# Two attention layers with adaptive normalisation, ordered by a build-time planner

A Trainium2 kernel in Tile, and a series of changes to it. Each change is traced through the code, then its result is given.

Every instruction or group of matmuls is first recorded as a `Node` in `Plan`, where `node` derives `deps` and `order` from masks of 32-element column blocks. `settle` then simulates five engines and hands the slots of each tag to planned tiles in creation order, and `emit` issues the nodes sorted by planned start. There each planned SBUF or PSUM tile is mapped to a home, a real tile of tag `{tag}_{place}` with `bufs=1`, which is replaced when the dtype at that place changes. Weights arrive by DMA in `raw` or `ktile(F32)` tiles; the split ones become high and low F32R parts that `mm3` multiplies into PSUM. Tile adds the semaphores for the emitted order.

## The inputs

The reference program's inputs, by name, type and shape:

~~~text
x: float32 [1, 256, 2048]
c: float32 [1, 2048]
ctx: float32 [1, 256, 2048]
c_ctx: float32 [2048]
norm_g: float32 [2, 2048]
ada_w: float32 [2, 2048, 6144]
ada_b: float32 [2, 6144]
swa_w_in: float32 [1, 2048, 5120]
swa_q_g: float32 [1, 128]
swa_k_g: float32 [1, 128]
swa_sink: float32 [1, 16]
swa_w_out: float32 [1, 2048, 2048]
mla_w_in: float32 [1, 2048, 2880]
mla_qa_g: float32 [1, 512]
mla_kva_g: float32 [1, 256]
mla_w_qb: float32 [1, 512, 3072]
mla_w_kvb: float32 [1, 256, 4096]
mla_qn_nope_g: float32 [1, 128]
mla_qn_pe_g: float32 [1, 64]
mla_kn_nope_g: float32 [1, 128]
mla_kn_pe_g: float32 [1, 64]
mla_w_out: float32 [1, 2048, 2048]
hyena_w_in: float32 [0, 2048, 8192]
hyena_conv_w: float32 [0, 3, 6144]
hyena_conv_b: float32 [0, 6144]
hyena_f_w1: float32 [0, 33, 64]
hyena_f_b1: float32 [0, 64]
hyena_f_w2: float32 [0, 64, 64]
hyena_f_b2: float32 [0, 64]
hyena_f_freq: float32 [0, 2, 64]
hyena_f_w3: float32 [0, 64, 8192]
hyena_skip: float32 [0, 2, 2048]
hyena_w_out: float32 [0, 2048, 2048]
diff_w_in: float32 [0, 2048, 8192]
diff_q_g: float32 [0, 128]
diff_k_g: float32 [0, 128]
diff_lq1: float32 [0, 128]
diff_lk1: float32 [0, 128]
diff_lq2: float32 [0, 128]
diff_lk2: float32 [0, 128]
diff_subln_g: float32 [0, 256]
diff_w_out: float32 [0, 2048, 2048]
~~~

## The kernel

This version passes the check below. Parts that the changes do not touch are left out, as marked.

~~~python
import heapq
import numpy as np
from contextlib import ExitStack
import concourse.bacc as bacc
import concourse.bass as bass
import concourse.tile as tile
from concourse import mybir
from concourse.bass_utils import run_bass_kernel_spmd
from concourse._compat import with_exitstack
F32 = mybir.dt.float32
F32R = mybir.dt.float32r
BF16 = mybir.dt.bfloat16
AF = mybir.ActivationFunctionType
ALU = mybir.AluOpType
AX = mybir.AxisListType.X
PSUM = bass.MemoryType.PSUM
P = 128
KT = 16
D = 2048
NX = 256
NT = 512
HQ = 16
EPS = 1e-6
GROUPS = [(0, 1), (1, 2), (3, 3), (6, 4), (10, 6)]
BATCHES = [(0, 1), (1, 1), (2, 1), (3, 1), (4, 2), (6, 2), (8, 2), (10, 4), (14, 2)]
EARLY = 3
POOL = 0.0
G0CUT = 13
FIRST = 6
EARLY1 = 3
SIDE = [0.85, 0.9, 0.8, 0.95, 1.0]
AHEAD_DMA, AHEAD_SPLIT, AHEAD_K = 0, 1, 6
LAT_T1, LAT_M1, LAT_ADA = 6.072, 6.867, 1.15
POOLA = [0.0] * 5
SLACK = 0
LAT_TQ = 2.061
FRAC = [0.32, 0.64, 0.82, 1.0]
G1, G1CUT = 0.9, 29
XONLY = 9
WB = 3
NORM0, NORM1 = 0, 0.95
LAT_PREP, LAT_T, LAT_M, LAT_KV, LAT_Q = 11.613, 7.0, 3.5, 12.878, 11.691
PAIR, PAIR_LAST, PER_M, PER_ML = 36.4, 23.522, 15.054, 13.26
class View:
    __slots__ = ("t", "ops", "idx", "parts", "dtype")
    def __init__(self, t, ops, idx, parts, dtype):
        self.t, self.ops, self.idx, self.parts, self.dtype = t, ops, idx, parts, dtype
    @property
    def shape(self):
        return (self.parts,) + self.idx.shape
    def _with(self, op, idx, parts=None, dtype=None):
        return View(self.t, self.ops + (op,), idx, parts or self.parts, dtype or self.dtype)
    def __getitem__(self, key):
        key = key if isinstance(key, tuple) else (key,)
        lo, hi, _ = key[0].indices(self.parts)
        return self._with(("get", key), self.idx[key[1:]], hi - lo)
    def rearrange(self, pattern, **sizes):
        left, right = [_axes(x) for x in pattern.split("->")]
        assert left[0] == ["p"] and right[0] == ["p"]
        dims = []
        for n, group in zip(self.idx.shape, left[1:]):
            known = 1
            for x in group:
                known *= sizes.get(x, 1)
            for x in group:
                dims.append((x, sizes.get(x, n // known)))
        names = [x for x, _ in dims]
        order = [names.index(x) for group in right[1:] for x in group]
        idx = self.idx.reshape([n for _, n in dims]).transpose(order)
        size = dict(dims)
        shape = [int(np.prod([size[x] for x in group])) for group in right[1:]]
        return self._with(("re", pattern, sizes), idx.reshape(shape))
    def unsqueeze(self, d):
        return self._with(("un", d), np.expand_dims(self.idx, d - 1))
    def to_broadcast(self, shape):
        return self._with(("bc", list(shape)), np.broadcast_to(self.idx, shape[1:]))
    def bitcast(self, dt):
        return self._with(("bit", dt), self.idx, dtype=dt)
    def mask(self):
        m = 0
        for b in np.unique(self.idx.ravel() >> 5):
            m |= 1 << int(b)
        return m
    def real(self):
        x = self.t.real
        for op in self.ops:
            if op[0] == "get":
                x = x[op[1]]
            elif op[0] == "re":
# ... lines 90 to 97 left out
def _axes(text):
    out, inside = [], None
    for w in text.replace("(", " ( ").replace(")", " ) ").split():
        if w == "(":
            inside = []
        elif w == ")":
            out.append(inside)
            inside = None
        elif inside is not None:
            inside.append(w)
        else:
            out.append([w])
    return out
class ToBe:
    def __init__(self, pool, shape, dt, tag, bufs, name, space):
        self.pool, self.shape, self.dt, self.tag = pool, shape, dt, tag
        self.bufs, self.name, self.space = bufs, name, space
        self.real = None
        self.writes, self.reads = [], []
        self.users = 0
        self.slot = None
        self.done = 0.0
class Node:
    __slots__ = ("eng", "emit", "occ", "lat", "key", "n", "deps", "outs", "left", "ready", "start",
                 "end", "news", "tiles", "alt", "need", "order")
    def __init__(self, eng, emit, occ, lat, key, n):
        self.eng, self.emit, self.occ, self.lat, self.key, self.n = eng, emit, occ, lat, key, n
        self.deps, self.order, self.outs, self.news = [], [], [], []
        self.ready, self.start, self.end, self.alt = 0.0, None, None, None
SEM = 100.0
DMA_LAT, DMA_RATE = 2000.0, 320.0
class Plan:
    def __init__(self, tc):
        self.tc, self.nc = tc, tc.nc
        self.nodes, self.tags = [], {}
        self.clock, self.lead_us = [0.0], 0.0
    def pool(self, real, bufs, space="SB"):
        plan = self
        class Pool:
            def tile(_, shape, dt, tag=None, name=None, bufs_=None, bufs=bufs):
                t = ToBe(real, list(shape), dt, tag, bufs, name, space)
                plan.tags.setdefault((space, tag), []).append(t)
                idx = np.arange(int(np.prod(shape[1:]))).reshape(shape[1:])
                return View(t, (), idx, shape[0], dt)
        return Pool()
    def dram(self, shape, dt, name):
        t = ToBe(None, list(shape), dt, None, 0, name, bass.MemoryType.DRAM)
        return View(t, (), np.arange(int(np.prod(shape[1:]))).reshape(shape[1:]), shape[0], dt)
    def lead(self, us):
        plan = self
# ... lines 148 to 153 left out
    def engine(self, name):
        plan = self
        real = {"PE": self.nc.tensor, "DVE": self.nc.vector, "ACT": self.nc.scalar,
                "POOL": self.nc.gpsimd, "SP": self.nc.sync}[name]
        class Engine:
            def __getattr__(_, op):
                def call(*args, **kw):
                    plan.add(name, real, op, args, kw)
                return call
        return Engine()
    def add(self, eng, real, op, args, kw):
        outs = [args[0]] + ([kw["accum_out"]] if "accum_out" in kw else [])
        ins = [x for x in args[1:] if isinstance(x, View)]
        ins += [v for k, v in kw.items() if isinstance(v, View) and k != "accum_out"]
        if op == "dma_start":
            outs = [x for x in outs if isinstance(x, View)]
        occ, lat = self.cost(eng, op, args, kw, ins)
        def emit():
            r = [x.real() if isinstance(x, View) else x for x in args]
            k = {n: x.real() if isinstance(x, View) else x for n, x in kw.items()}
            getattr(real, op)(*r, **k)
        self.node(eng, emit, occ, lat, outs, ins)
    def group(self, eng, calls, occ, lat):
        real = {"PE": self.nc.tensor}[eng]
        outs, ins = [], []
        for op, args, kw in calls:
            outs.append(args[0])
            ins += [x for x in list(args[1:]) + list(kw.values()) if isinstance(x, View)]
        def emit():
            for op, args, kw in calls:
                getattr(real, op)(*[x.real() if isinstance(x, View) else x for x in args],
                                  **{n: x.real() if isinstance(x, View) else x for n, x in kw.items()})
        self.node(eng, emit, occ, lat, outs, ins)
    def node(self, eng, emit, occ, lat, outs, ins):
        v = Node(eng, emit, occ, lat, self.clock[0] - self.lead_us, len(self.nodes))
        deps, order = set(), set()
        tiles = {}
        for x in ins:
            tiles.setdefault(id(x.t), [x.t, 0, 0])[1] |= x.mask()
        for x in outs:
            tiles.setdefault(id(x.t), [x.t, 0, 0])[2] |= x.mask()
        for t, r, w in tiles.values():
            for m, e in t.writes:
                if m & (r | w):
                    (order if e.eng == eng == "PE" else deps).add(e.n)
            if w:
                for m, e in t.reads:
                    if m & w:
                        (order if e.eng == eng else deps).add(e.n)
                t.writes = [(m & ~w, e) for m, e in t.writes if m & ~w]
                t.reads = [(m & ~w, e) for m, e in t.reads if m & ~w]
                t.writes.append((w, v))
            if r:
                t.reads.append((r, v))
            if w and t.space != bass.MemoryType.DRAM:
                v.news.append(t)
            t.users += 1
        v.deps, v.order = sorted(deps - {v.n}), sorted(order - deps - {v.n})
        v.tiles = [t for t, _, _ in tiles.values()]
        self.nodes.append(v)
    def cost(self, eng, op, args, kw, ins):
        n = 1
        for d in args[0].shape[1:]:
            n *= d
        for x in ins:
            n = max(n, int(np.prod(x.shape[1:]))) if eng != "PE" else n
        psum = any(isinstance(x, View) and x.t.space == bass.MemoryType.PSUM for x in list(args) + ins)
        if eng == "PE":
            if op == "transpose":
                return 109.0, 275.0
            f32 = args[1].dtype == F32 if len(args) > 1 else kw["lhsT"].dtype == F32
            occ = 4 * n / 2.4 + 200 if f32 else max(54.0, 0.428 * n + 8)
            return occ, occ + 165
        if eng == "DVE":
            d = n / 0.96 + 150
            if op == "tensor_scalar" and not psum:
                d = n / 1.92 + 160
            if op in ("memset",):
                d = n / 0.96 + 60
            if op == "reciprocal":
                d = 8 * n / 0.96 + 150
            if any(int(np.prod(x.shape[1:])) == 1 for x in ins) and n > 1:
                d += 60
            return d - 65 + (80 if "accum_out" in kw else 0) * 0, d + (80 if "accum_out" in kw else 0)
        if eng == "ACT":
            d = 165 + 0.833 * n + 60 * sum(int(np.prod(x.shape[1:])) == 1 for x in ins[1:])
            if "accum_out" in kw:
                d += 193
            return d - 50, d
        if eng == "POOL":
            return (700.0, 720.0) if n < 3 else (1010.0, 1030.0)
        b = 4 * n * args[0].shape[0]
        return 60.0, b
    def settle(self):
        nodes = self.nodes
        users = {}
        for v in reversed(nodes):
            for d in v.deps:
                w = nodes[d]
                w.key = min(w.key, v.key - (v.lat if v.eng != "SP" else DMA_LAT) / 1000.0 - 0.04)
        for v in nodes:
            v.outs = []
            for t in v.tiles:
                users[id(t)] = users.get(id(t), 0) + 1
        for v in nodes:
            v.left = len(v.deps) + len(v.order)
            for d in v.deps:
                nodes[d].outs.append((v, True))
            for d in v.order:
                nodes[d].outs.append((v, False))
        engines = ("PE", "DVE", "ACT", "POOL", "SP")
        free = dict.fromkeys(engines, 0.0)
        pipe = [0.0]
        waiting = {e: [] for e in engines}
        able = {e: [] for e in engines}
        parked = {}
        head = dict.fromkeys(self.tags, 0)
        slots = {}
        for tag, tiles in self.tags.items():
            slots[tag] = [(0.0, i, None) for i in range(max(t.bufs for t in tiles))]
        left = users
        def offer(v):
            for t in v.news:
                if t.slot is None:
                    parked.setdefault(id(t), []).append(v)
                    return
            heapq.heappush(waiting[v.eng], (max([v.ready] + [t.slot for t in v.news]), v.n, v))
        def give(tag):
            tiles = self.tags[tag]
            while head[tag] < len(tiles) and slots[tag]:
                t = tiles[head[tag]]
                head[tag] += 1
                if not t.users:
                    continue
                s = min(slots[tag], key=lambda s: (s[2] not in (None, t.dt), s[0], s[1]))
                slots[tag].remove(s)
                t.slot, t.place = s[:2]
                for v in parked.pop(id(t), ()):
                    offer(v)
        for tag in self.tags:
            give(tag)
        for v in nodes:
            if not v.left:
                offer(v)
        out = []
        while len(out) < len(nodes):
            best = None
            for e in engines:
                if able[e]:
                    at = free[e]
                elif waiting[e]:
                    at = max(free[e], waiting[e][0][0])
                else:
                    continue
                if best is None or at < best[0]:
                    best = (at, e)
            if best is None:
                stuck = [v for v in nodes if v.start is None][:6]
                raise AssertionError(("stuck", len(out), [(v.n, v.eng, v.left, [(t.name, t.slot) for t in v.news]) for v in stuck]))
            at, e = best
            while waiting[e] and waiting[e][0][0] <= at:
                _, _, v = heapq.heappop(waiting[e])
                heapq.heappush(able[e], (v.key, v.n, v))
            _, _, v = heapq.heappop(able[e])
            v.start = at
            free[e] = at + v.occ
            if e == "SP":
                begin = max(at + v.occ, pipe[0])
                pipe[0] = begin + v.lat / DMA_RATE
                v.end = pipe[0] + DMA_LAT
            else:
                v.end = at + v.lat
            out.append(v)
            for w, full in v.outs:
                if full:
                    w.ready = max(w.ready, v.end + (SEM if w.eng != e else 25.0))
                else:
                    w.ready = max(w.ready, at + v.occ)
                w.left -= 1
                if not w.left:
                    offer(w)
            for t in v.tiles:
                t.done = max(t.done, v.end if e != "PE" else at + v.occ + 120)
                left[id(t)] -= 1
                if not left[id(t)] and t.space != bass.MemoryType.DRAM:
                    tag = (t.space, t.tag)
                    slots[tag].append((t.done + SEM, t.place, t.dt))
                    give(tag)
        return sorted(out, key=lambda v: (v.start, v.n))
    def emit(self):
        order = self.settle()
        homes = {}
        size = {tag: max(int(np.prod(t.shape[1:])) for t in ts) for tag, ts in self.tags.items()}
        for v in order:
            for t in v.tiles:
                if t.real is None:
                    if t.space == bass.MemoryType.DRAM:
                        t.real = self.tc.dram_tile(t.shape, t.dt, name=t.name)
                        continue
                    tag = (t.space, t.tag)
                    own = t.bufs == 1
                    had = homes.get((tag, t.place))
                    if had is None or had[0] != t.dt:
                        had = homes[tag, t.place] = t.dt, t.pool.tile(
                            t.shape if own else [P, size[tag]], t.dt,
                            tag=f"{t.tag}_{t.place}", name=f"{t.name}_{t.place}", bufs=1)
                    x = had[1]
                    if not own:
                        x = x[:, :int(np.prod(t.shape[1:]))]
                        if len(t.shape) == 3:
                            x = x.rearrange("p (a b) -> p a b", b=t.shape[2])
                    t.real = x
            v.emit()
        return order
def _ada_shape(b):
    m = -(-2 * b // 4)
    return m, 2 * b // m, 2 * b * P, KT * 2 * b * P // 512
def _win_pieces():
    out = []
    for k0, nk in GROUPS:
        for c in range(6):
            for u in range(0, nk, 2):
                out.append((k0 + u, min(2, nk - u), c))
    return out
@with_exitstack
def tile_hybrid_two_layer(ctx: ExitStack, tc: tile.TileContext, a: dict):
    plan = Plan(tc)
    PE, V, S, G, SP = [plan.engine(x) for x in ("PE", "DVE", "ACT", "POOL", "SP")]
    cp = plan.pool(ctx.enter_context(tc.tile_pool(name="cp", bufs=1)), 1)
    hp = plan.pool(ctx.enter_context(tc.tile_pool(name="hp", bufs=32)), 32)
    ap_ = plan.pool(ctx.enter_context(tc.tile_pool(name="accp", bufs=24)), 24)
    bp = plan.pool(ctx.enter_context(tc.tile_pool(name="bp", bufs=8)), 8)
    wp = plan.pool(ctx.enter_context(tc.tile_pool(name="wp", bufs=4)), 4)
    sp = plan.pool(ctx.enter_context(tc.tile_pool(name="sp", bufs=2)), 2)
    pm = plan.pool(ctx.enter_context(tc.tile_pool(name="pm", bufs=4, space=PSUM)), 4, bass.MemoryType.PSUM)
    ps_ = plan.pool(ctx.enter_context(tc.tile_pool(name="psp", bufs=4, space=PSUM)), 4, bass.MemoryType.PSUM)
# ... lines 390 to 393 left out
    def const(name, shape, dt=F32):
        t = cp.tile(shape, dt, tag=name, name=name)
        SP.dma_start(t, a[name])
        return t
    def tmp():
        return sp.tile([P, 512], F32, tag="t2k", name=nm("t"), bufs=4)
    def small(n, tag):
        return sp.tile([P, n], F32, tag=tag, name=nm(tag), bufs=6)
    def mmps():
        return pm.tile([P, 512], F32, tag="mm", name=nm("mm"))
    def tpps():
        return ps_.tile([P, 512], F32, tag="s", name=nm("tp"))
    def sps():
        return ps_.tile([P, 512], F32, tag="s", name=nm("s"))
    def htile(dt=F32R):
        return hp.tile([P, 512], dt, tag="h", name=nm("h"))
    def atile(dt=F32):
        return ap_.tile([P, 512], dt, tag="acc", name=nm("acc"))
    def ktile(dt=F32R):
        return bp.tile([P, 512], dt, tag="k", name=nm("k"))
    def qtile(dt=F32R):
        return bp.tile([P, 512], dt, tag="q", name=nm("q"), bufs=4)
    def ntile(dt=F32):
        return sp.tile([P, 256], dt, tag="kn", name=nm("kn"), bufs=3)
    def f(t):
        return t.bitcast(F32)
# ... lines 420 to 425 left out
    head = [0]
    done = set()
    cur = [None]
    plan.clock = clock
    run = []
    class together:
        def __init__(self, extra=0.0):
            self.extra = extra
        def __enter__(self):
            run.append([])
        def __exit__(self, *x):
            calls = run.pop()
            occ = self.extra + sum(c[3] for c in calls)
            plan.group("PE", [c[:3] for c in calls], occ, occ + 165.0)
    def mm(ps, l, r, start, stop, share=1, **k):
        n = 1
        for d in r.shape[1:]:
            n *= d
        occ = (4 * n / 2.4 / share + (0 if share > 1 else 10) if l.dtype == F32 else max(54.0, 0.428 * n + 10))
        c = ("matmul", (ps,), dict(lhsT=l, rhs=r, start=start, stop=stop, **k), occ)
        if run:
            run[-1].append(c)
        else:
            plan.group("PE", [c[:3]], occ, occ + 165.0)
        clock[0] += (n / 2400.0 + 0.003) * (4 if l.dtype == F32 else 1) / share
    def mm3(ps, lh, ll, rh, rl, first, last):
        with together():
            mm(ps, lh, rh, first, False)
            mm(ps, lh, rl, False, False)
            mm(ps, ll, rh, False, last)
    def tr(dst, src):
# ... lines 457 to 460 left out
    def run_due():
        while True:
            due = [e for e in pend if e[0] <= clock[0]]
            if not due:
                return
            e = min(due, key=lambda x: x[0])
            pend.remove(e)
            e[1]()
    def ensure(key):
        for e in [x for x in pend if x[2] == key]:
            if e in pend:
                pend.remove(e)
                e[1]()
    def flush():
        while pend:
            e = min(pend, key=lambda x: x[0])
            pend.remove(e)
            e[1]()
    def piece(src, n, gen, split_it=True, key=None):
        queue.append(dict(src=src, n=n, gen=gen, split=split_it, key=key))
    def call(fn, key=None):
        queue.append(dict(src=None, gen=fn, key=key))
    def ahead():
# ... lines 484 to 486 left out
        for j in range(i, min(len(queue), i + 40)):
            t = queue[j]
            if t["src"] is None:
                continue
            kind = t.get("kind", "w")
            if "raw" not in t and n[kind] <= wk[kind]:
                if kind == "w":
                    t["raw"] = wp.tile([P, 1024], F32, tag="raw", name=nm("raw"))
                else:
                    t["raw"] = ktile(F32)
                SP.dma_start(t["raw"][:, :t["n"]], t["src"])
            n[kind] += 1
        n = 0
        for j in range(i, min(len(queue), i + 40)):
            t = queue[j]
            if t["src"] is None or not t["split"]:
                continue
            if n > AHEAD_SPLIT or "raw" not in t:
                break
            if "w" not in t:
                c = t["n"]
                hi = wp.tile([P, 1024], F32R, tag="whi", name=nm("whi"), bufs=2)
                lo = wp.tile([P, 1024], F32R, tag="wlo", name=nm("wlo"), bufs=2)
                S.copy(hi[:, :c], t["raw"][:, :c])
                cut = c - int(c * t.get("pool", POOL)) // 64 * 64
                if cut:
                    V.tensor_tensor(lo[:, :cut], t["raw"][:, :cut], f(hi[:, :cut]), op=ALU.subtract)
# ... lines 514 to 518 left out
    def step():
        if cur[0] is None:
            if head[0] >= len(queue):
                return False
            t = queue[head[0]]
            if t.get("wait") and t["wait"] not in done:
                return False
            ahead()
            if t["src"] is None:
                t["gen"]()
                if t["key"]:
                    done.add(t["key"])
                head[0] += 1
                return True
# ... lines 533 to 536 left out
        except StopIteration:
            t = queue[head[0]]
            if t["key"]:
                done.add(t["key"])
            cur[0] = None
            head[0] += 1
        return True
    def pump(end):
        while clock[0] < end:
            run_due()
            if clock[0] >= end:
                break
            if not step():
                if not pend:
                    break
                e = min(pend, key=lambda x: x[0])
                pend.remove(e)
                e[1]()
    def until(key):
        while key not in done:
            run_due()
            if not step():
                if not pend:
                    raise AssertionError(key)
                e = min(pend, key=lambda x: x[0])
                pend.remove(e)
                e[1]()
    def rsq(dst, src, n, eps):
        V.tensor_scalar(dst, src, eps, None, ALU.add)
        G.tensor_tensor(dst, dst, mhalf[:, :n], op=ALU.pow)
    mhalf = cp.tile([P, 16], F32, tag="mhalf", name="mhalf")
    V.memset(mhalf, -0.5)
    ones = cp.tile([P, P], F32, tag="ones", name="ones")
# ... lines 570 to 572 left out
    sil = cp.tile([P, KT, 32], F32, tag="sil", name="sil")
# ... lines 574 to 583 left out
    for kt in range(KT):
        t = xk[kt] = htile(F32) if kt < KT - 1 else qtile(F32)
        SP.dma_start(t, a["xT"][:, kt, :])
        if kt < 2:
            S.activation(ssq[kt], t, AF.Square)
# ... lines 589 to 595 left out
    ada = [cp.tile([P, 2, 48], F32, tag=f"ada{i}", name=f"ada{i}") for i in range(2)]
    def ada_finish(ps, layer, cols, m, then):
        sb = tmp()
        V.tensor_copy(sb[:, :m * P], ps[:, :m * P])
        def later():
            tp = tpps()
            if len(cols) == 2:
                for i in range(2):
                    mm(tp[:, :64], sb[:, :P], ident[:, 64 * i:64 * (i + 1)], i == 0, i == 1)
# ... lines 605 to 608 left out
            for j, cs in enumerate(cols):
                i = 0
                while i < len(cs):
                    e = i + 1
                    while e < len(cs) and cs[e] == cs[e - 1] + 1:
                        e += 1
                    c0, n = cs[i], e - i
# ... lines 616 to 626 left out
    def mm_ada(ps, ck, j, w, n, half=1):
        mm(ps[32 * j:32 * j + 32, :n], sil[:, ck, :], w, ck < half, ck >= KT - half, 4,
           tile_position=(0, 32 * j))
    def ada_first_tasks(bi):
# ... lines 631 to 634 left out
        box = {}
        out = []
        def gen(q):
            def g(w):
                if q == 0:
                    box["ps"] = sps()
                    box["w"] = []
                r = 512 // n
                half = 4 // ng
                box["w"] += [(q * r + u, w[:, u * n:(u + 1) * n]) for u in range(r)]
                if len(box["w"]) < 4:
                    return
                with together(340.0):
                    for i, wu in box["w"]:
                        ck, j = divmod(i, ng)
                        mm_ada(box["ps"], ck, j + ng * (ck % half), wu, n, half)
                box["w"] = []
                yield
            return g
        for q in range(npc):
            src = a["ada0"][off + q * P * 512:off + (q + 1) * P * 512].rearrange("(p n) -> p n", p=P)
            out.append(dict(src=src, n=512, gen=gen(q), split=False, key=None, kind="k"))
        def fin():
            cols = []
            for j in range(ng):
                cols.append([k0 + nt if nt < b else 16 + k0 + nt - b
                             for nt in range(j * m, (j + 1) * m)])
            defer(LAT_ADA, ada_finish(box["ps"], 0, cols, m, lambda: ada_g(0, k0, b)), ("ada0", bi))
        out.append(dict(src=None, gen=fin, key=None))
        return out
    def ada_rest_tasks(sec, hf):
        box = {}
        out = []
        def gen(ck):
            def g(w):
                if ck == 0:
                    box["ps"] = mmps()
                with together(340.0):
                    for j in range(4):
                        mm_ada(box["ps"], ck, j, w[:, j * 256:(j + 1) * 256], 256)
                yield
            return g
        for ck in range(KT):
            out.append(dict(src=a["ada1"][sec, hf, ck], n=1024, gen=gen(ck), split=False, key=None))
        def fin():
            cols = [[16 * sec + 8 * hf + 2 * j + i for i in range(2)] for j in range(4)]
            then = (lambda: ada_g(1, 8 * hf, 8)) if sec == 1 else (lambda: None)
            defer(LAT_ADA, ada_finish(box["ps"], 1, cols, 2, then), ("ada1", sec))
        out.append(dict(src=None, gen=fin, key=None))
        return out
    gv = {}
    def gate_prepare(layer, nv, alloc):
        gv[layer] = dict(cb=[])
        def one(i):
            def g():
                if i == 0:
                    gv[layer]["acc"] = ntile()[:, :64 * nv].rearrange("p (v n q) -> p v n q", v=nv, n=KT)
                t = alloc(i)
                if layer == 0:
                    G.tensor_copy(t[:, :1], f(h[2][1][:, :1]))
                SP.dma_start(t, a["crow"][i].partition_broadcast(P))
                th = tmp()
                S.activation(th, t, AF.Tanh, scale=0.5)
                V.scalar_tensor_tensor(t, th, 1.0, t, op0=ALU.add, op1=ALU.mult)
                gv[layer]["cb"].append(t)
            return dict(src=None, gen=g, key=None)
        return [one(i) for i in range(4 * nv)]
    def gate0_tile(i):
# ... lines 703 to 705 left out
        return sp.tile([P, 512], F32, tag=tag, name=nm("cb"), bufs=3 if tag == "p" else 2)
# ... lines 707 to 709 left out
            def g(w):
                for q in range(2):
                    for v in range(nv):
                        sl = slice(q * 512, (q + 1) * 512)
                        cb = gv[layer]["cb"][v * 4 + hf * 2 + q]
                        jk = tmp()
                        c0 = hf * 2 + q
                        V.scalar_tensor_tensor(jk, w[:, sl], 0.5, cb, op0=ALU.mult, op1=ALU.mult,
                                               accum_out=gv[layer]["acc"][:, v, n, c0:c0 + 1])
                return
                yield
# ... lines 721 to 733 left out
    def merge(main, side, part=1.0):
        out, k, done_ = [], 0, 0
        total = sum(t.get("wt", 1) for t in main)
        for i, t in enumerate(main):
            out.append(t)
            done_ += t.get("wt", 1)
            want = min(len(side), int(done_ * len(side) / (total * part) + 1e-6))
            if i == len(main) - 1:
                want = len(side)
            while k < want:
                out.append(side[k])
# ... lines 745 to 782 left out
        def g(wh, wl):
            if kt0 == k0:
                cps[c] = [mmps() for _ in range(4)]
            for t in range(4):
                ts_ = slice(t * P, (t + 1) * P)
                for u in range(n):
                    kt = kt0 + u
                    hh, hl = h[kt]
                    ws = slice(u * 512, (u + 1) * 512)
                    mm3(cps[c][t], hh[:, ts_], hl[:, ts_], wh[:, ws], wl[:, ws],
                        kt == k0, kt == k0 + nk - 1)
                    yield
        return g
    def qkv_evac(gi, c):
        def g():
            for t in range(4):
                if gi == 0:
                    acc[c, t] = atile()
                    S.copy(acc[c, t], cps[c][t])
                else:
                    V.tensor_tensor(acc[c, t], acc[c, t], cps[c][t], op=ALU.add)
                if gi == len(GROUPS) - 1 and c >= 2:
                    d = plan.dram([P, 512], F32, name=nm("spill"))
                    SP.dma_start(d, acc[c, t])
                    acc[c, t] = d
            if gi == len(GROUPS) - 1 and c == 0:
                swa_kv(0)
            if gi == len(GROUPS) - 1 and 2 <= c:
                swa_q(0, c - 2)
        return g
    def force(bi):
        return dict(src=None, gen=lambda: ensure(("ada0", bi)), key=None)
    gb = cp.tile([P, 384], F32, tag="gb", name="gb")
    gcol = cp.tile([P, 4], F32, tag="gcol", name="gcol")
    sinkb = cp.tile([P, HQ], F32, tag="sinkb", name="sinkb")
    nsink = cp.tile([P, HQ], F32, tag="nsink", name="nsink")
    masks = cp.tile([P, 3, P], BF16, tag="masks", name="masks")
    def rope_table(name, src, g, dim):
        qr = dim // 4
        t = cp.tile([P, 2, 2, dim], F32, tag=name, name=name)
# ... lines 823 to 831 left out
    def tables():
        for t, n in ((gb, "gb"), (gcol, "gcol"), (sinkb, "sinkb"), (masks, "masks")):
            SP.dma_start(t, a[n])
        V.tensor_scalar(nsink, sinkb, -1.0, None, ALU.mult)
        rope1 = tmp().rearrange("p (a t d) -> p a t d", a=2, t=2)
        SP.dma_start(rope1, a["rope1"])
        rope2 = tmp()[:, :256].rearrange("p (a t d) -> p a t d", a=2, t=2)
        SP.dma_start(rope2, a["rope2"])
        tabs["q"] = rope_table("rq_t", rope1, gb[:, 0:128], 128)
        tabs["k"] = rope_table("rk_t", rope1, gb[:, 128:256], 128)
# ... lines 842 to 860 left out
    def pv_t(pa, nk):
        out = []
        for kp in range(nk // 2):
# ... lines 864 to 868 left out
            ph = sp.tile([P, 512], F32R, tag="pth", name=nm("pth"), bufs=2)
            pl = sp.tile([P, 512], F32R, tag="ptl", name=nm("ptl"), bufs=2)
# ... lines 871 to 921 left out
    def swa_q(p, t):
# ... lines 923 to 931 left out
        rq = sp.tile([P, 2], F32, tag="rq", name=nm("rq"), bufs=6)
# ... lines 933 to 952 left out
    def swa_unit(p, t):
# ... lines 954 to 959 left out
        st = sp.tile([P, 5, 2], F32, tag="st", name=nm("st"), bufs=6)
        pa = []
        for j in range(2):
# ... lines 963 to 974 left out
            pp = sp.tile([P, 512], F32, tag="p", name=nm("p"), bufs=3)
# ... lines 976 to 1003 left out
            def g(wh, wl):
                if hf == 0:
                    box["ps"] = mmps()
                ps = box["ps"]
                for u in range(8):
                    kt = hf * 8 + u
                    us = slice(u * P, (u + 1) * P)
                    hh, hl = h[kt] if n == NT else h1[0][kt]
                    mm3(ps[:, :n], wh[:, us], wl[:, us], hh, hl, kt == 0, kt == KT - 1)
                    yield
# ... lines 1014 to 1090 left out
            def g(wh, wl):
                if ka == 0:
                    box["ps"] = mmps()
                for kt in range(ka, kb):
                    us = slice((kt - ka) * P, (kt - ka + 1) * P)
                    oh, ol = o0[kt]
                    mm3(box["ps"][:, vs], wh[:, us], wl[:, us], oh[:, vs], ol[:, vs],
                        kt == 0, kt == KT - 1)
                    if kt % 2 == 1 or v0 < v1:
                        yield
# ... lines 1101 to 1201 left out
        def g(wh, wl):
            if pr == 0:
                box["y"] = [mmps() for _ in range(2)]
            for t in range(2):
                for u in range(2):
                    kt = 2 * pr + u
                    hh, hl = h1[0][kt]
                    ts_ = slice(t * P, (t + 1) * P)
                    ws = slice(u * 512, (u + 1) * 512)
                    mm3(box["y"][t], hh[:, ts_], hl[:, ts_], wh[:, ws], wl[:, ws],
                        kt == 0, kt == KT - 1)
                    yield
        return g
    def mwx_piece(pr):
        def g(wh, wl):
            if pr == 0:
                box["x"] = [sps() for _ in range(2)] + [mmps() for _ in range(2)]
            for t in range(4):
                for u in range(2):
                    kt = 2 * pr + u
                    hh, hl = h1[t // 2][kt]
                    ts_ = slice((t % 2) * P, (t % 2 + 1) * P)
                    ws = slice(u * 320, (u + 1) * 320)
                    mm3(box["x"][t][:, :320], hh[:, ts_], hl[:, ts_], wh[:, ws], wl[:, ws],
                        kt == 0, kt == KT - 1)
                    yield
# ... lines 1228 to 1288 left out
    SC = 192.0 ** -0.5
    kv1, q1, sg1, o1 = {}, {}, {}, {}
    def kv_task(p):
        def g(wh, wl):
            kt_ = ktile if p % 2 == 0 else (lambda: atile(F32R))
            kh, kl, vh, vl = [[kt_() for _ in range(2)] for _ in range(4)]
            kv1[p] = (kh, kl, vh, vl)
            for t in range(4):
                ch, cl = [lat["ckvT", i, t] for i in range(2)]
                ps = mmps()
                for kt in range(2):
                    ws = slice(kt * 512, (kt + 1) * 512)
                    ks = slice(kt * P, (kt + 1) * P)
                    mm3(ps, ch[:, ks], cl[:, ks], wh[:, ws], wl[:, ws],
                        kt == 0, kt == 1)
                vsl = slice((t % 2) * 256, (t % 2 + 1) * 256)
                split(ps[:, 256:], vh[t // 2][:, vsl], vl[t // 2][:, vsl])
                kc = ntile()
                S.copy(kc, ps[:, :256])
                ps = kc
                ss = small(2, "ss2")
                sumsq(ps, 2, P, ss, P ** -0.5)
                rr = small(2, "rr2")
                rsq(rr, ss, 2, EPS)
                if t % 2 == 0:
                    kn = tmp()
                for j in range(2):
                    js = slice(j * P, (j + 1) * P)
                    kd = kn[:, j * 256 + (t % 2) * P:j * 256 + (t % 2 + 1) * P]
                    V.scalar_tensor_tensor(kd, ps[:, js], rr[:, j:j + 1], gb2[1][:, 384:512],
                                           op0=ALU.mult, op1=ALU.mult)
                def later(kn=kn, th=t // 2):
                    tp = tpps()
                    for i in range(4):
                        tr(tp[:, i * P:(i + 1) * P], kn[:, i * P:(i + 1) * P])
                    for j in range(2):
                        hs = slice(th * 256, (th + 1) * 256)
                        split(tp[:, j * 256:(j + 1) * 256], kh[j][:, hs], kl[j][:, hs])
                if t % 2 == 1:
                    defer(LAT_KV, later, ("kv1", p))
                yield
        return g
    def q_task(p, hf):
        def g(wh, wl):
            if hf == 0:
                box["q"] = [mmps() for _ in range(2)]
            pss = box["q"]
            for t in range(2):
                for u in range(2):
                    kt = hf * 2 + u
                    ws = slice(u * 384, (u + 1) * 384)
                    ch, cl = [lat["cqT", i, kt // 2, t][:, (kt % 2) * P:(kt % 2 + 1) * P]
                              for i in range(2)]
                    mm3(pss[t][:, :384], ch, cl,
                        wh[:, ws], wl[:, ws], kt == 0, kt == 3)
                    yield
            if hf == 0:
                return
            qt_ = qtile if p % 2 == 0 else (lambda: atile(F32R))
            qh, ql, qp = [qt_().rearrange("p (j c) -> p j c", j=2) for _ in range(3)]
            q1[p] = (qh, ql, qp)
            for t in range(2):
                ts_ = slice(t * P, (t + 1) * P)
                ps = tmp()
                S.copy(ps[:, :384], pss[t][:, :384])
                ss = small(4, "ss")
                sumsq(ps, 2, P, ss[:, 0:2], P ** -0.5 / SC)
                sumsq(ps[:, 256:384], 2, 64, ss[:, 2:4], 0.125 / SC)
                rr = small(4, "rk")
                rsq(rr, ss, 4, EPS / (SC * SC))
                qn = tmp()
                for j in range(2):
                    js = slice(j * P, (j + 1) * P)
                    V.scalar_tensor_tensor(qn[:, js], ps[:, js], rr[:, j:j + 1], gb2[1][:, 256:384],
                                           op0=ALU.mult, op1=ALU.mult)
                qe = ntile()
                qr_, sc_ = qn[:, 256:384], qn[:, 384:512]
                V.tensor_tensor(qe[:, :128].rearrange("p (j c) -> p j c", j=2),
                                ps[:, 256:384].rearrange("p (j c) -> p j c", j=2),
                                rr[:, 2:4].unsqueeze(2).to_broadcast([P, 2, 64]), op=ALU.mult)
                rope(qr_, sc_, qe[:, :128], tabs["q2"], t, 2, 64)
                st2 = ntile(F32R)
                sv = st2.rearrange("p (j w c) -> p j w c", j=2, w=2)
                qv = qr_.rearrange("p (j c) -> p j c", j=2)
                S.copy(sv[:, :, 0, :], qv)
                V.tensor_tensor(sv[:, :, 1, :], qv, f(sv[:, :, 0, :]), op=ALU.subtract)
                def later(ts_=ts_, qn=qn, st2=st2):
                    tp = tpps()
                    for j in range(2):
                        js = slice(j * P, (j + 1) * P)
                        tr(tp[:, js], qn[:, js])
                    for j in range(2):
                        js = slice(j * P, (j + 1) * P)
                        tr(tp[:, 256 + j * P:256 + (j + 1) * P], f(st2[:, js]))
                    split(tp[:, :256].rearrange("p (j c) -> p j c", j=2), qh[:, :, ts_], ql[:, :, ts_])
                    V.tensor_copy(qp[:, :, ts_], tp[:, 256:].rearrange("p (j c) -> p j c", j=2))
                defer(LAT_Q + LAT_TQ * t, later, ("q1", p))
# ... lines 1386 to 1392 left out
    def mla_unit(p, j):
        kh, kl, vh, vl = kv1[p]
        qh, ql, qp = q1[p]
        st = sp.tile([P, 3, 2], F32, tag="st", name=nm("st"), bufs=6)
        pa = []
        for t in range(2):
# ... lines 1399 to 1404 left out
            pp = sp.tile([P, 512], F32, tag="p", name=nm("p"), bufs=3)
# ... lines 1406 to 1460 left out
            def g(wh, wl):
                if ka == 0:
                    box["ps"] = mmps()
                for kt in range(ka, kb):
                    us = slice((kt - ka) * P, (kt - ka + 1) * P)
                    mm3(box["ps"][:, :NX], wh[:, us], wl[:, us], *o1[kt], kt == 0, kt == KT - 1)
                    if kt % 2 == 1:
                        yield
# ... lines 1469 to 1522 left out
def _tables(dim):
# ... lines 1524 to 1526 left out
    col = np.tile(np.arange(64, dtype=np.float32), rows)
# ... lines 1528 to 1539 left out
def _cols(v):
    return np.asarray(v).reshape(-1, P).T
def _layout(i):
    C = np.ascontiguousarray
# ... lines 1544 to 1603 left out
def kernel(**inputs):
# ... lines 1605 to 1609 left out
    aps = {n: nc.dram_tensor(n, v.shape, mybir.dt.from_np(v.dtype), kind="ExternalInput").ap()
           for n, v in arrays.items()}
    aps["out"] = nc.dram_tensor("out", (KT, P, NX), F32, kind="ExternalOutput").ap()
# ... lines 1613 to 1621 left out
~~~

## The check

Each version is built for the chip and then run in the instruction-level simulator with its race detector on. The run must end, and the outputs must be finite and agree with the reference within bounds. A version can fail by a data race (a PSUM bank conflict among them), a semaphore race, a deadlock, NaN or inf, wrong values, a read of memory that it has not written, or a refusal by the build. The simulator fills memory that was never written with NaN and refuses most reads of bytes that still belong to an earlier tile. Tile gives a tile its slot at its first write; tiles of one tag take their slots in the order in which the code first writes them, while other ready work may be reordered; a deadlock over slots is found when the kernel is built.

## Change 1, to the kernel above

~~~diff
--- before.py
+++ after.py
@@ -124,7 +124,7 @@
         self.eng, self.emit, self.occ, self.lat, self.key, self.n = eng, emit, occ, lat, key, n
         self.deps, self.order, self.outs, self.news = [], [], [], []
         self.ready, self.start, self.end, self.alt = 0.0, None, None, None
-SEM = 100.0
+SEM = 40.0
 DMA_LAT, DMA_RATE = 2000.0, 320.0
 class Plan:
     def __init__(self, tc):
@@ -205,7 +205,7 @@
                 t.writes.append((w, v))
             if r:
                 t.reads.append((r, v))
-            if w and t.space != bass.MemoryType.DRAM:
+            if not t.users and t.space != bass.MemoryType.DRAM:
                 v.news.append(t)
             t.users += 1
         v.deps, v.order = sorted(deps - {v.n}), sorted(order - deps - {v.n})
@@ -247,10 +247,6 @@
     def settle(self):
         nodes = self.nodes
         users = {}
-        for v in reversed(nodes):
-            for d in v.deps:
-                w = nodes[d]
-                w.key = min(w.key, v.key - (v.lat if v.eng != "SP" else DMA_LAT) / 1000.0 - 0.04)
         for v in nodes:
             v.outs = []
             for t in v.tiles:
@@ -441,7 +437,7 @@
         n = 1
         for d in r.shape[1:]:
             n *= d
-        occ = (4 * n / 2.4 / share + (0 if share > 1 else 10) if l.dtype == F32 else max(54.0, 0.428 * n + 10))
+        occ = (4 * n / 2.4 / share + 10 if l.dtype == F32 else max(54.0, 0.428 * n + 10))
         c = ("matmul", (ps,), dict(lhsT=l, rhs=r, start=start, stop=stop, **k), occ)
         if run:
             run[-1].append(c)
@@ -644,7 +640,7 @@
                 box["w"] += [(q * r + u, w[:, u * n:(u + 1) * n]) for u in range(r)]
                 if len(box["w"]) < 4:
                     return
-                with together(340.0):
+                with together(330.0):
                     for i, wu in box["w"]:
                         ck, j = divmod(i, ng)
                         mm_ada(box["ps"], ck, j + ng * (ck % half), wu, n, half)
@@ -669,7 +665,7 @@
             def g(w):
                 if ck == 0:
                     box["ps"] = mmps()
-                with together(340.0):
+                with together(330.0):
                     for j in range(4):
                         mm_ada(box["ps"], ck, j, w[:, j * 256:(j + 1) * 256], 256)
                 yield
~~~

The change registers a tile in `v.news` only at its first node in program order, drops the backward pass over `key` in `settle`, and retunes `SEM` and some matmul occupancy costs. Two things are to be checked: whether no node writing another part of a tile can start before that tile's `t.slot` is given, and whether `settle` still completes with the unpropagated keys.

In `kv_task`, `split(ps[:, 256:], vh[t // 2][:, vsl], vl[t // 2][:, vsl])` writes columns 0:256 of a tile at even `t` and 256:512 at odd `t`. Their masks hold blocks 0 to 7 and 8 to 15, so `m & (r | w)` is zero and no edge joins them. The second writer finds `t.users` above zero, so its `news` is empty and `offer` queues it once its source is ready, slot or no slot.

`give` serves `tiles[head[tag]]` in creation order whatever the `key`, and a granted slot is never lost. The kernel above completes, and here no node waits for more than it does there, so `settle` completes and sets the `t.place` of every tile in use.

`emit` then meets such an early F32R write of tag `k` while the home at its place is still the F32 one first made for a `ktile(F32)` tile. `had[0] != t.dt` asks for a second tile of a tag with `bufs=1`. The only slot is freed by that home's last access, emitted later and kept behind the blocked write by the emitted order, which `tc.manual_schedule()` fixes. Write waits for slot, slot for access, access for write: deadlock. Where dtypes match, data would be overwritten instead, but the build stops first.

Verdict: it deadlocks.

Result: the version deadlocked.

~~~text
DeadlockException: Deadlock detected!
Tile k943_7_2182 (needed by I-2183, InstTensorTensor from kernel.py::174) is waiting for a slot of tag 'k_7' of pool 'bp' (bufs=1); all of that tag's slots are held by k45_7_141.
If the tiles on a line above must be live at the same time, raise bufs= for their tag or give some of them another tag.
  line 1609, in kernel: with tile.TileContext(nc, schedule_with_timeline_sim=True) as tc:
~~~

## Change 2, to the kernel above

~~~diff
--- before.py
+++ after.py
@@ -247,10 +247,6 @@
     def settle(self):
         nodes = self.nodes
         users = {}
-        for v in reversed(nodes):
-            for d in v.deps:
-                w = nodes[d]
-                w.key = min(w.key, v.key - (v.lat if v.eng != "SP" else DMA_LAT) / 1000.0 - 0.04)
         for v in nodes:
             v.outs = []
             for t in v.tiles:
~~~

The change deletes the loop in `settle` that pulled each node's `key` earlier to suit its dependents, leaving the keys set from `clock`. Two things are to be checked: whether every tile in `slots` is still released so that `settle` schedules all nodes, and whether `deps` and `order` alone keep every read and write in a correct sequence whatever the `key` values.

`key` decides only `heapq.heappush(able[e], (v.key, v.n, v))`, the choice among nodes of one engine that could already start. Slots go to `tiles[head[tag]]` in creation order, and `slots[tag].append(...)` returns one when `left[id(t)]` reaches zero. No node can take a slot meant for another tile, so a node that can start stays able to. Another choice moves start times but not the set of nodes that become able. The kernel above schedules all of them, so this version does too.

`node` gives each access an edge to the latest overlapping earlier writes, and each write one to the overlapping reads since those; older accesses come before these through their own edges. A full edge sets `w.ready` past `v.end`, an order edge to at least `at + v.occ`, so every edge runs forward in `v.start`. Every writer has its tile in `news` and starts no earlier than `t.slot`, which is 0.0 or the former tile's `t.done + SEM`. The sorted emission thus asks for a new home only after the last access to the old one, and Tile's semaphores keep that order.

Verdict: it passes the check.

Result: the version passed the check.

## Change 3, on top of change 2

~~~diff
--- before.py
+++ after.py
@@ -124,7 +124,7 @@
         self.eng, self.emit, self.occ, self.lat, self.key, self.n = eng, emit, occ, lat, key, n
         self.deps, self.order, self.outs, self.news = [], [], [], []
         self.ready, self.start, self.end, self.alt = 0.0, None, None, None
-SEM = 100.0
+SEM = 40.0
 DMA_LAT, DMA_RATE = 2000.0, 320.0
 class Plan:
     def __init__(self, tc):
@@ -205,7 +205,7 @@
                 t.writes.append((w, v))
             if r:
                 t.reads.append((r, v))
-            if w and t.space != bass.MemoryType.DRAM:
+            if not t.users and t.space != bass.MemoryType.DRAM:
                 v.news.append(t)
             t.users += 1
         v.deps, v.order = sorted(deps - {v.n}), sorted(order - deps - {v.n})
@@ -271,7 +271,7 @@
         def offer(v):
             for t in v.news:
                 if t.slot is None:
-                    parked.setdefault(id(t), []).append(v)
+                    parked[id(t)] = v
                     return
             heapq.heappush(waiting[v.eng], (max([v.ready] + [t.slot for t in v.news]), v.n, v))
         def give(tag):
@@ -284,7 +284,8 @@
                 s = min(slots[tag], key=lambda s: (s[2] not in (None, t.dt), s[0], s[1]))
                 slots[tag].remove(s)
                 t.slot, t.place = s[:2]
-                for v in parked.pop(id(t), ()):
+                v = parked.pop(id(t), None)
+                if v is not None:
                     offer(v)
         for tag in self.tags:
             give(tag)
@@ -437,7 +438,7 @@
         n = 1
         for d in r.shape[1:]:
             n *= d
-        occ = (4 * n / 2.4 / share + (0 if share > 1 else 10) if l.dtype == F32 else max(54.0, 0.428 * n + 10))
+        occ = (4 * n / 2.4 / share + 10 if l.dtype == F32 else max(54.0, 0.428 * n + 10))
         c = ("matmul", (ps,), dict(lhsT=l, rhs=r, start=start, stop=stop, **k), occ)
         if run:
             run[-1].append(c)
@@ -640,7 +641,7 @@
                 box["w"] += [(q * r + u, w[:, u * n:(u + 1) * n]) for u in range(r)]
                 if len(box["w"]) < 4:
                     return
-                with together(340.0):
+                with together(330.0):
                     for i, wu in box["w"]:
                         ck, j = divmod(i, ng)
                         mm_ada(box["ps"], ck, j + ng * (ck % half), wu, n, half)
@@ -665,7 +666,7 @@
             def g(w):
                 if ck == 0:
                     box["ps"] = mmps()
-                with together(340.0):
+                with together(330.0):
                     for j in range(4):
                         mm_ada(box["ps"], ck, j, w[:, j * 256:(j + 1) * 256], 256)
                 yield
~~~

The change lists a tile in `v.news` only for its first node, holds one node per tile in `parked`, and alters `SEM` and matmul costs. Two things are to be checked: whether `parked` never has to hold two nodes for one tile, and whether every later writer of a tile is ordered after the previous occupant of its `place` has finished.

`t.users` is zero only at the first node that touches a tile and grows by one at each. Exactly one node therefore lists a tile in `news`, and `parked[id(t)] = v` never replaces another entry. The single parked node is enough.

Later writers carry no such entry. `split(ps[:, 256:], vh[t // 2][:, vsl], vl[t // 2][:, vsl])` fills columns 0:256 at even `t` and 256:512 at odd `t`; mask blocks 0 to 7 and 8 to 15 do not meet, so no edge in `deps` or `order` joins the halves. The odd half can start as soon as its source is ready, even with the former occupant of its `place` still in use.

Such a write, to an F32R tile of tag `k`, reaches `emit` while the place's home is still the F32 one first made for a `ktile(F32)` tile. `had[0] != t.dt` requests another tile with `bufs=1`. One slot exists; its holder's last access is emitted afterwards and stands, in the emitted order that `tc.manual_schedule()` fixes, behind the blocked write. Each waits for the other: deadlock. Equal dtypes would give overwritten data, but only when run.

Verdict: it deadlocks.

Result: the version deadlocked.

~~~text
DeadlockException: Deadlock detected!
Tile k943_7_2182 (needed by I-2183, InstTensorTensor from kernel.py::174) is waiting for a slot of tag 'k_7' of pool 'bp' (bufs=1); all of that tag's slots are held by k45_7_141.
If the tiles on a line above must be live at the same time, raise bufs= for their tag or give some of them another tag.
  line 1610, in kernel: with tile.TileContext(nc, schedule_with_timeline_sim=True) as tc:
~~~

## Change 4, on top of change 2

~~~diff
--- before.py
+++ after.py
@@ -124,7 +124,7 @@
         self.eng, self.emit, self.occ, self.lat, self.key, self.n = eng, emit, occ, lat, key, n
         self.deps, self.order, self.outs, self.news = [], [], [], []
         self.ready, self.start, self.end, self.alt = 0.0, None, None, None
-SEM = 100.0
+SEM = 40.0
 DMA_LAT, DMA_RATE = 2000.0, 320.0
 class Plan:
     def __init__(self, tc):
@@ -338,27 +338,13 @@
         return sorted(out, key=lambda v: (v.start, v.n))
     def emit(self):
         order = self.settle()
-        homes = {}
-        size = {tag: max(int(np.prod(t.shape[1:])) for t in ts) for tag, ts in self.tags.items()}
         for v in order:
             for t in v.tiles:
                 if t.real is None:
                     if t.space == bass.MemoryType.DRAM:
                         t.real = self.tc.dram_tile(t.shape, t.dt, name=t.name)
-                        continue
-                    tag = (t.space, t.tag)
-                    own = t.bufs == 1
-                    had = homes.get((tag, t.place))
-                    if had is None or had[0] != t.dt:
-                        had = homes[tag, t.place] = t.dt, t.pool.tile(
-                            t.shape if own else [P, size[tag]], t.dt,
-                            tag=f"{t.tag}_{t.place}", name=f"{t.name}_{t.place}", bufs=1)
-                    x = had[1]
-                    if not own:
-                        x = x[:, :int(np.prod(t.shape[1:]))]
-                        if len(t.shape) == 3:
-                            x = x.rearrange("p (a b) -> p a b", b=t.shape[2])
-                    t.real = x
+                    else:
+                        t.real = t.pool.tile(t.shape, t.dt, tag=t.tag, name=t.name, bufs=t.bufs)
             v.emit()
         return order
 def _ada_shape(b):
@@ -437,7 +423,7 @@
         n = 1
         for d in r.shape[1:]:
             n *= d
-        occ = (4 * n / 2.4 / share + (0 if share > 1 else 10) if l.dtype == F32 else max(54.0, 0.428 * n + 10))
+        occ = (4 * n / 2.4 / share + 10 if l.dtype == F32 else max(54.0, 0.428 * n + 10))
         c = ("matmul", (ps,), dict(lhsT=l, rhs=r, start=start, stop=stop, **k), occ)
         if run:
             run[-1].append(c)
@@ -640,7 +626,7 @@
                 box["w"] += [(q * r + u, w[:, u * n:(u + 1) * n]) for u in range(r)]
                 if len(box["w"]) < 4:
                     return
-                with together(340.0):
+                with together(330.0):
                     for i, wu in box["w"]:
                         ck, j = divmod(i, ng)
                         mm_ada(box["ps"], ck, j + ng * (ck % half), wu, n, half)
@@ -665,7 +651,7 @@
             def g(w):
                 if ck == 0:
                     box["ps"] = mmps()
-                with together(340.0):
+                with together(330.0):
                     for j in range(4):
                         mm_ada(box["ps"], ck, j, w[:, j * 256:(j + 1) * 256], 256)
                 yield
~~~

The change makes `emit` request a separate pool tile for each planned tile under its shared `tag` and `bufs`, instead of reusing fixed `homes`, and retunes some costs. Two things are to be checked: whether the emitted order of first writes and releases lets every tag obtain slots without deadlock, and whether tiles of differing shape or dtype can share one tag's slots.

Every node that writes a tile lists it in `news`, so it starts no earlier than `t.slot`. A slot comes back as `t.done + SEM`, and `t.done` is past the start of the tile's last node, with `SEM` at 40 as well. `settle` never has more than `max(t.bufs for t in tiles)` tiles of a tag granted at once. In the order sorted by `v.start`, a first write therefore meets at most `bufs - 1` unfinished tiles of its tag; all others first written before it have every access emitted before it. Work done in that order always finds a free slot, so no circle over slots can form. The changed costs only move start times.

Tags do mix kinds: `k` holds F32 and F32R, `st` has shapes `[P, 5, 2]` and `[P, 3, 2]`. Tile sizes a tag's slots to its largest tile and reserves bytes, so either fits, in the space of one home per place. The printed users of a shared tag pass equal `bufs`: 6 for `st`, 3 for `p`. `View.real` starts from `t.real`, now already of the planned shape.

Verdict: it passes the check.

Result: the version passed the check.

## Change 5, to the kernel above

~~~diff
--- before.py
+++ after.py
@@ -205,7 +205,7 @@
                 t.writes.append((w, v))
             if r:
                 t.reads.append((r, v))
-            if w and t.space != bass.MemoryType.DRAM:
+            if not t.users and t.space != bass.MemoryType.DRAM:
                 v.news.append(t)
             t.users += 1
         v.deps, v.order = sorted(deps - {v.n}), sorted(order - deps - {v.n})
~~~

The change puts a tile into `v.news` only at the first node that touches it, where before every node writing it was listed. Two things are to be checked: whether each writer of a disjoint part of a tile still starts only after the former tile in that `place` is finished, and whether the first node touching each tile in program order writes it.

A tile can have writers on parts that do not meet. `split(ps[:, 256:], vh[t // 2][:, vsl], vl[t // 2][:, vsl])` takes columns 0:256 at even `t`, mask blocks 0 to 7, and 256:512 at odd `t`, blocks 8 to 15. `node` links neither to the other. With `not t.users` the odd half has no `news` entry, so `offer` looks at no slot and the half may start while the former tile of that `place` is still used.

The first node does write in the printed uses: `mm3` for `cps[c][t]`, `SP.dma_start` for `t["raw"]`, the even half for `vh`. That place holds.

`settle` has fixed every `t.place` before `emit` reaches an early F32R write of tag `k`. The home there is still the F32 one first made for a `ktile(F32)` tile, so `had[0] != t.dt` asks for a second tile where `bufs=1`. The single slot goes free after that home's last access, emitted later and held back, in the emitted order that `tc.manual_schedule()` fixes, by the write itself. Write, slot and access wait in a ring. Places of one dtype would lose data silently, but the build deadlocks before any run.

Verdict: it deadlocks.

Result: the version deadlocked.

~~~text
DeadlockException: Deadlock detected!
Tile k943_7_2171 (needed by I-2172, InstTensorTensor from kernel.py::174) is waiting for a slot of tag 'k_7' of pool 'bp' (bufs=1); all of that tag's slots are held by k45_7_123.
If the tiles on a line above must be live at the same time, raise bufs= for their tag or give some of them another tag.
  line 1613, in kernel: with tile.TileContext(nc, schedule_with_timeline_sim=True) as tc:
~~~
